# AdaLN-modulated mLSTM mixing layer followed by a gated convolutional feed-forward network

A Trainium2 kernel in raw Bass, and a series of changes to it. Each change is traced through the code, then its result is given.

The kernel streams weights through four `raw` slots loaded by SP; ACT splits each half of a matmul weight into a rounded part `w_hi`, DVE computes the remainder `w_lo`, and PE sums hi-by-hi, hi-by-lo and lo-by-hi products in PSUM. In the mLSTM part a loop over `H` = 8 heads runs on PE, ACT, DVE and Pool at once, with the eighth head traced separately on PE, ACT and DVE. In each head PE writes a broadcast of `m_sel` into `ps` bank 0, the scores into bank 1, and the value products with their denominators into banks 2 and 3. DVE and ACT turn these into `probs`, `h_tok` and `gated`, and Pool finishes the output gate and computes the head norm's `h_rstd` and `o_lo`. All order between engines comes from counting semaphores, several of which Pool raises at the start so that a first use finds its buffer free.

## The inputs

The reference program's inputs, by name, type and shape:

~~~text
x: float32 [1, 256, 2048]
c: float32 [1, 2048]
l0_w_mod: float32 [2048, 12288]
l0_b_mod: float32 [12288]
l0_w_in: float32 [2048, 6160]
l0_gate_bias: float32 [16]
l0_h_norm: float32 [2048]
l0_w_out: float32 [2048, 2048]
l0_w_up: float32 [2048, 11264]
l0_conv_w: float32 [3, 11264]
l0_conv_b: float32 [11264]
l0_w_down: float32 [5632, 2048]
l1_w_mod: float32 [2048, 12288]
l1_b_mod: float32 [12288]
l1_w_qkv: float32 [2048, 2560]
l1_q_norm: float32 [64]
l1_k_norm: float32 [64]
l1_sinks: float32 [32]
l1_w_out: float32 [2048, 2048]
l1_w_up: float32 [2048, 11264]
l1_conv_w: float32 [3, 11264]
l1_conv_b: float32 [11264]
l1_w_down: float32 [5632, 2048]
~~~

## The kernel

This version passes the check below. Parts that the changes do not touch are left out, as marked.

~~~python
import concourse.bass as bass
from concourse import mybir
from contextlib import ExitStack
def hybrid_mlstm_convffn_adaln_kernel(nc, x_d, c_d, w_mod, b_mod, w_in, gate_bias, h_norm, w_out,
                                      w_up, conv_w, conv_b, w_down, out_d):
    f32 = mybir.dt.float32
    f32r = mybir.dt.float32r
    ALU = mybir.AluOpType
    ACT = mybir.ActivationFunctionType
    ds = bass.ds
    P = 128
    SEQ, D = x_d.shape[1], x_d.shape[2]
    TB = SEQ // P
    KT = D // P
    H = gate_bias.shape[0] // 2
    DV = h_norm.shape[0] // H
    DK = (w_in.shape[1] - 2 * H * DV - 2 * H) // (2 * H)
    F = w_down.shape[0]
    FT = F // P
    COL_K, COL_V, COL_O, COL_G = H * DK, 2 * H * DK, 2 * H * DK + H * DV, 2 * H * DK + 2 * H * DV
    EPS, GATE_CAP = 1e-6, 15.0
    QUARTER = 512
    UNIT = D
    HALF = UNIT // 2
    MASKED = 1e4
    assert (TB, KT, DK, DV, H) == (2, 16, 128, 256, 8) and FT == 44
    U_V, U_HEAD, U_OUT = 0, 16, 48
    CHUNKS = [16, 16, 12]
# ... lines 29 to 33 left out
    N_UNITS = u
    F_TILE = [0, 16, 32]
    MODS_ALONE = 2 * KT
    A_HEAD = 0
# ... lines 38 to 43 left out
    Y_OUT, Y_DOWN = 0, [4, 8, 12]
    C_SH1, C_SC1, C_G1, C_SH2, C_SC2, C_G2 = (D * n for n in range(6))
    MOD_ORDER = [C_SC1, C_SH1, C_G1, C_SC2, C_SH2, C_G2]
    with ExitStack() as ctx:
        def sem(name):
            return ctx.enter_context(nc.semaphore(name))
        KB = 1024
        BASE = (nc.sbuf_base + 63) // 64 * 64
        def place(name, shape, offset, dt=f32):
            return nc.alloc_sbuf_tensor_at(name, shape, dt, offset=BASE + offset)
# ... lines 54 to 90 left out
        m_row = place("m_row", [H, SEQ], 85 * KB)
        m_sel = place("m_sel", [H, SEQ], 82 * KB)
        h_tok = place("h_tok", [P, TB, DV], 82 * KB)
        gated = place("gated", [P, 2 * SEQ], 86 * KB)
        conv_gate = place("conv_gate", [P, 2, SEQ], 80 * KB)
        conv_val = place("conv_val", [P, 2, SEQ], 82 * KB)
        act_full = place("act_full", [P, 2, SEQ], 84 * KB)
        ident = place("ident", [P, P], tail)
        ones = place("ones", [P, P], tail + 512)
        mask = place("mask", [P, SEQ], tail + KB)
        o_sig = place("o_sig", [P, 2 * SEQ], tail + 2 * KB)
        y_tmp = place("y_tmp", [P, TB, QUARTER], tail + 2 * KB)
        cT = place("cT", [P, KT], tail + 6144)
        hnT = place("hnT", [P, KT], tail + 6208)
        cvT = place("cvT", [P, 4 * 2 * FT], tail + 6272)
        scale_p = place("scale_p", [P, KT], tail + 7680)
        shift_p = place("shift_p", [P, KT], tail + 7744)
        a_em = place("a_em", [P, 4, H], tail + 7808)
        small = place("small", [P, 13, TB], tail + 7936)
        (ss, ms, rstd, neg_den, den_abs, den_max, rden, h_ss, h_ms, h_rstd, minus_half) = (
            small[:, n, :] for n in range(11))
        gate_b, gate_b15 = small[0:H, 11, :], small[0:H, 12, :]
        ps = ctx.enter_context(nc.psum_tensor("ps", [P, 8, 512], f32))
        c_in, hn_in, cv_in, gb_in = sem("c_in"), sem("hn_in"), sem("cv_in"), sem("gb_in")
        sp_began, pool_began = sem("sp_began"), sem("pool_began")
        x_in = [sem(f"x_in{t}") for t in range(TB)]
        wg_in = sem("wg_in")
        consts_made = sem("consts_made")
        pool_step = sem("pool_step")
        raw_in = [sem(f"raw_in{s}") for s in range(4)]
        raw_done = sem("raw_done")
        w_hi_made = sem("w_hi_made")
        half_done = sem("half_done")
        mod_in = [sem(f"mod_in{s}") for s in range(2)]
        mod_done = sem("mod_done")
        acc_cleared = sem("acc_cleared")
        acc_ready = [sem(f"acc_ready{s}") for s in range(2)]
        colsum_done = sem("colsum_done")
        silu_c = sem("silu_c")
        params_T = sem("params_T")
        params_made = sem("params_made")
        sc_made = sem("sc_made")
        sq_made = sem("sq_made")
        ms_made = sem("ms_made")
        rstd_made = sem("rstd_made")
        xn_made = sem("xn_made")
        xT_ready = sem("xT_ready")
        xT_copied = sem("xT_copied")
        hm_hi_made, hm_full, hm_made = sem("hm_hi_made"), sem("hm_full"), sem("hm_made")
        v_copied = sem("v_copied")
        wg_hi_made, wg_made = sem("wg_hi_made"), sem("wg_made")
        g_ready, g_copied, g_rows = sem("g_ready"), sem("g_copied"), sem("g_rows")
        gb_scaled = sem("gb_scaled")
        th_made, ef_made, lf_made = sem("th_made"), sem("ef_made"), sem("lf_made")
        b_made, a_made, m_made, nm_made, em_made = (sem("b_made"), sem("a_made"), sem("m_made"),
                                                    sem("nm_made"), sem("em_made"))
        aem_ready, aem_made = sem("aem_ready"), sem("aem_made")
        g_summed, g_bc_made = sem("g_summed"), sem("g_bc_made")
        a_free = sem("a_free")
        m_sel_made = sem("m_sel_made")
        scores_made = sem("scores_made")
        gaps_made = sem("gaps_made")
        exp_made, probs_made, pv_done = sem("exp_made"), sem("probs_made"), sem("pv_done")
        den_step, rden_made = sem("den_step"), sem("rden_made")
        h_ss_made, h_ms_made, h_rstd_made = sem("h_ss_made"), sem("h_ms_made"), sem("h_rstd_made")
        h_made, hT_ready, sig_made = sem("h_made"), sem("hT_ready"), sem("sig_made")
        gated_made, o_hi_made, o_made = sem("gated_made"), sem("o_hi_made"), sem("o_made")
        y_scaled = sem("y_scaled")
        x_added = sem("x_added")
        conv_base, tap1_made = sem("conv_base"), sem("tap1_made")
        silu_made, act_hi_made, prod_made = sem("silu_made"), sem("act_hi_made"), sem("prod_made")
        pair_done = sem("pair_done")
        out_stored = sem("out_stored")
        RAW0 = 8 + 2 * MODS_ALONE
        def mod_rows(t):
            return ds(t * P, P)
        def a_src(w, col):
            return w[:, ds(col, P)].rearrange("(k p) n -> p k n", p=P)
        def b_src(w, row, col):
            return w[ds(row, 4 * P), ds(col, QUARTER)].rearrange("(k p) n -> p k n", p=P)
        block = ctx.enter_context(nc.Block())
        @block.sync
        def _(sp):
            def load(use, src, shape_k, plus=0):
                sp.wait_ge(raw_done, plus * 2 + 2 * use + 2)
                sp.sem_inc(sp_began, 1)
                dst = raw[:, use % 4, :].rearrange("p (k n) -> p k n", k=shape_k)
                sp.dma_start(dst, src).then_inc(raw_in[use % 4], 16)
            def load_mod(m, tile, col, plus=0):
                sp.wait_ge(mod_done, plus + m - MODS_ALONE + 1)
                sp.sem_inc(sp_began, 1)
                sp.dma_start(mod_raw[:, m % 2, :], w_mod[mod_rows(tile), col:col + D])\
                  .then_inc(mod_in[m % 2], 16)
            for n in range(2):
                with sp.Fori(0, KT // 4) as i:
                    for r in range(4):
                        load(KT * n + r, w_mod[mod_rows(4 * i + r), MOD_ORDER[n]:MOD_ORDER[n] + D],
                             1, plus=4 * i)
            W0 = MODS_ALONE
            with sp.Fori(0, 2) as i:
                for r in range(8):
                    load(W0 + U_V + r, b_src(w_in, 4 * P * (r % 4), COL_V + QUARTER * (2 * i + r // 4)),
                         4, plus=8 * i)
                    load_mod(2 * KT + r, 8 * i + r, C_G1, plus=8 * i)
            load(W0 + U_HEAD, a_src(w_in, COL_K), KT)
            load(W0 + U_HEAD + 1, a_src(w_in, 0), KT)
            with sp.Fori(0, H - 1) as h:
                load(W0 + U_HEAD + 2, a_src(w_in, COL_O + DV * h), KT, plus=4 * h)
                load_mod(3 * KT, 2 * h, C_SC2, plus=2 * h)
                load(W0 + U_HEAD + 3, a_src(w_in, COL_O + DV * h + P), KT, plus=4 * h)
                load(W0 + U_HEAD + 4, a_src(w_in, COL_K + DK * (h + 1)), KT, plus=4 * h)
                load_mod(3 * KT + 1, 2 * h + 1, C_SC2, plus=2 * h)
                load(W0 + U_HEAD + 5, a_src(w_in, DK * (h + 1)), KT, plus=4 * h)
            load(W0 + U_OUT - 2, a_src(w_in, COL_O + DV * (H - 1)), KT)
            load_mod(4 * KT - 2, KT - 2, C_SC2)
            load(W0 + U_OUT - 1, a_src(w_in, COL_O + DV * (H - 1) + P), KT)
            load_mod(4 * KT - 1, KT - 1, C_SC2)
            with sp.Fori(0, 2) as i:
                for r in range(8):
                    load(W0 + U_OUT + r, b_src(w_out, 4 * P * (r % 4), QUARTER * (2 * i + r // 4)),
                         4, plus=8 * i)
                    load_mod(4 * KT + r, 8 * i + r, C_SH2, plus=8 * i)
            for n, tiles in enumerate(CHUNKS):
                with sp.Fori(0, tiles // 2) as i:
                    for r in range(4):
                        col = P * (F_TILE[n] + r // 2) + (F if r % 2 else 0)
# ... lines 217 to 219 left out
                if tiles == 16:
                    with sp.Fori(0, 2) as i:
                        for r in range(8):
                            load(W0 + U_DOWN[n] + r,
                                 b_src(w_down, P * F_TILE[n] + 4 * P * (r % 4), QUARTER * (2 * i + r // 4)),
                                 4, plus=8 * i)
                else:
                    for r in range(tiles):
                        g = tiles // 4
                        load(W0 + U_DOWN[n] + r,
                             b_src(w_down, P * F_TILE[n] + 4 * P * (r % g), QUARTER * (r // g)), 4)
            for q in range(4):
                for t in range(TB):
                    sp.wait_ge(x_added, 2 + 2 * (Y_DOWN[-1] + q) + t + 1)
                    sp.dma_start(out_d[0, t * P:(t + 1) * P, q * QUARTER:(q + 1) * QUARTER],
                                 x[:, t, q * QUARTER:(q + 1) * QUARTER]).then_inc(out_stored, 16)
            sp.wait_ge(out_stored, 16 * 4 * TB)
        @block.gpsimd
        def _(pool):
            pool.sem_inc(raw_done, 8)
            pool.sem_inc(mod_done, 2)
            pool.sem_inc(v_copied, 4)
            pool.sem_inc(y_scaled, 4)
            pool.sem_inc(x_added, 2)
            pool.sem_inc(pair_done, 2)
            for free, count in ((scores_made, 1), (probs_made, 1), (pv_done, 1), (h_made, 2),
                                (gated_made, 2), (o_made, 1)):
                pool.sem_inc(free, count)
            nc.gpsimd.memset(ident[:], 0.0).then_inc(pool_step, 1)
            nc.gpsimd.memset(mask[:], 0.0).then_inc(pool_step, 1)
            pool.wait_ge(pool_step, 2)
            nc.gpsimd.affine_select(out=ident[:], in_=ident[:], compare_op=ALU.not_equal, fill=1.0,
                                    base=0, pattern=[[-1, P]], channel_multiplier=1)\
                     .then_inc(consts_made, 1)
            nc.gpsimd.affine_select(out=mask[:, 0:P], in_=mask[:, 0:P], compare_op=ALU.is_ge,
                                    fill=MASKED, base=0, pattern=[[1, P]], channel_multiplier=-1)\
                     .then_inc(consts_made, 1)
            nc.gpsimd.memset(ones[:], 1.0).then_inc(consts_made, 1)
            nc.gpsimd.memset(minus_half, -0.5).then_inc(consts_made, 1)
            def clear_acc(n):
                if n >= 2:
                    pool.wait_ge(colsum_done, n - 1)
                nc.gpsimd.memset(acc[:, n % 2, :], 0.0).then_inc(acc_cleared, 1)
                pool.wait_ge(acc_cleared, n + 1)
                col = MOD_ORDER[n]
                pool.dma_start(acc[0:1, n % 2, :], b_mod[col:col + D].rearrange("(a n) -> a n", a=1))\
                    .then_inc(acc_ready[n % 2], 16)
            def rstd_of_x(n):
                pool.wait_ge(sq_made, TB * (n + 1))
                nc.gpsimd.tensor_scalar(ms, ss, 1.0 / D, EPS, ALU.mult, ALU.add)\
                         .then_inc(ms_made, 1)
                pool.wait_ge(ms_made, n + 1)
                nc.gpsimd.tensor_tensor(rstd, ms, minus_half, ALU.pow).then_inc(rstd_made, 1)
            clear_acc(0)
            clear_acc(1)
            rstd_of_x(0)
            pool.wait_ge(xT_ready, KT // 2)
            pool.dma_start(wg_raw[:].rearrange("p (k n) -> p k n", k=KT),
                           w_in[:, COL_G:COL_G + 2 * H].rearrange("(k p) n -> p k n", p=P))\
                .then_inc(wg_in, 16)
            nc.gpsimd.memset(ones_row[:], 1.0).then_inc(consts_made, 1)
            pool.wait_ge(wg_in, 16)
            wg_hi2 = wg_hi[:].rearrange("p k n -> p (k n)")
            nc.gpsimd.tensor_copy(wg_hi2, wg_raw[:]).then_inc(wg_hi_made, 1)
            pool.wait_ge(wg_hi_made, 1)
            nc.gpsimd.tensor_tensor(wg_lo[:].rearrange("p k n -> p (k n)"), wg_raw[:],
                                    wg_hi2.bitcast(f32), ALU.subtract).then_inc(wg_made, 1)
            clear_acc(2)
            clear_acc(3)
            def head(h):
                pool.wait_ge(a_free, 4 + A_HEAD + 4 * h + 4)
                pool.sem_inc(pool_began, 1)
                nc.gpsimd.tensor_scalar(o_sig[:], o_sig[:], 0.5, 0.5, ALU.mult, ALU.add)\
                         .then_inc(sig_made, 1)
                pool.wait_ge(h_ss_made, 2 * h + 2)
                pool.sem_inc(pool_began, 1)
                nc.gpsimd.tensor_scalar(h_ms, h_ss, 1.0 / DV, EPS, ALU.mult, ALU.add)\
                         .then_inc(h_ms_made, 1)
                pool.wait_ge(h_ms_made, h + 1)
                nc.gpsimd.tensor_tensor(h_rstd, h_ms, minus_half, ALU.pow)\
                         .then_inc(h_rstd_made, 1)
                pool.wait_ge(o_hi_made, h + 1)
                nc.gpsimd.tensor_tensor(o_lo[:, ds(2 * SEQ * h, 2 * SEQ)], gated[:],
                                        o_hi[:, ds(2 * SEQ * h, 2 * SEQ)].bitcast(f32),
                                        ALU.subtract).then_inc(o_made, 1)
            with pool.Fori(0, H) as h:
                head(h)
            pool.wait_ge(o_made, H + 1)
            clear_acc(4)
            def add_y(yq, i=0):
                for t in range(TB):
                    pool.wait_ge(y_scaled, 4 + 2 * (yq + i) + t + 1)
                    part = x[:, t, ds((yq % 4 + i) * QUARTER, QUARTER)]
                    nc.gpsimd.tensor_tensor(part, part, y_tmp[:, t, :], ALU.add).then_inc(x_added, 1)
            with pool.Fori(0, 4) as i:
                add_y(Y_OUT, i)
            rstd_of_x(1)
            clear_acc(5)
            for n, tiles in enumerate(CHUNKS):
                with pool.Fori(0, tiles // 2) as i:
                    for k in range(2):
                        pair = PAIR0[n] + k
                        unit = A_UP[n] + 2 * k + 1
                        part = ds((2 * i + k) * SEQ, SEQ)
                        pool.wait_ge(silu_made, 2 * i + pair + 1)
                        pool.wait_ge(a_free, 4 + 4 * i + unit + 1)
                        nc.gpsimd.tensor_tensor(act_full[:, k, :], conv_gate[:, k, :],
                                                conv_val[:, k, :], ALU.mult).then_inc(prod_made, 1)
                        pool.wait_ge(prod_made, 2 * i + pair + 1)
                        pool.wait_ge(act_hi_made, 2 * i + pair + 1)
                        nc.gpsimd.tensor_tensor(act_lo[:, part], act_full[:, k, :],
                                                act_hi[:, part].bitcast(f32), ALU.subtract)\
# ... lines 332 to 335 left out
        def _(act):
            def split_hi(v, plus=0):
                if v >= 2 * N_UNITS:
                    return
                if v % 2 == 0:
                    act.wait_ge(raw_in[v // 2 % 4], 16 * (MODS_ALONE // 4 + v // 8 + 1) + 2 * plus)
                nc.scalar.activation(w_hi[:, v % 4, :],
                                     raw[:, v // 2 % 4, (v % 2) * HALF:(v % 2 + 1) * HALF],
                                     ACT.Copy).then_inc(w_hi_made, 1)
            def first_half(u, plus=0):
                act.wait_ge(half_done, 2 * u + 1 + plus)
                split_hi(2 * u + 4, plus)
            def second_half(u, plus=0):
                act.wait_ge(half_done, 2 * u + 2 + plus)
            def sums_of_squares():
                for t in range(TB):
                    nc.scalar.activation(xn[:, t, :], x[:, t, :], ACT.Square,
                                         accum_out=ss[:, t:t + 1]).then_inc(sq_made, 1)
            def normalise(n):
                act.wait_ge(rstd_made, n + 1)
                for t in range(TB):
                    nc.scalar.activation(xn[:, t, :], x[:, t, :], ACT.Copy,
                                         scale=rstd[:, t:t + 1]).then_inc(xn_made, 1)
            def copy_xT(n):
                for g in range(KT // 2):
                    act.wait_ge(xT_ready, n * KT // 2 + g + 1)
                    nc.scalar.activation(xnT[:, 2 * g:2 * g + 2, :].rearrange("p k t -> p (k t)"),
                                         ps[:, 4 + g % 4, :], ACT.Copy).then_inc(xT_copied, 1)
            def modulate_hi(n, first, last):
                for k in range(first, last):
                    nc.scalar.activation(hm_hi[:, k, :], xnT[:, k, :], ACT.Identity,
                                         bias=shift_p[:, k:k + 1], scale=scale_p[:, k:k + 1])\
                             .then_inc(hm_hi_made, 1)
# ... lines 369 to 391 left out
            def scale_shift(n, bank, out, plus_one):
                act.wait_ge(colsum_done, n + 1)
                if plus_one:
                    nc.scalar.activation(out[:], ps[:, bank, 0:KT], ACT.Copy, bias=1.0)\
                             .then_inc(sc_made, 1)
                else:
                    nc.scalar.activation(out[:], ps[:, bank, 0:KT], ACT.Copy).then_inc(sc_made, 1)
# ... lines 399 to 417 left out
            def copy_g_bc(n):
                for b in range(4):
                    act.wait_ge(g_summed, 4 * n + b + 1)
                    nc.scalar.activation(g_bc[:, b * QUARTER:(b + 1) * QUARTER], ps[:, 4 + b, :],
                                         ACT.Copy).then_inc(a_free, 1)
# ... lines 423 to 430 left out
                                 scale=1.0 / GATE_CAP).then_inc(th_made, 1)
            nc.scalar.activation(th_f[:], ps[0:H, 1, SEQ:2 * SEQ], ACT.Tanh, bias=gate_b15[:, 1:2],
                                 scale=1.0 / GATE_CAP).then_inc(th_made, 1)
            act.wait_ge(th_made, 2)
            nc.scalar.activation(exp_f[:], th_f[:], ACT.Exp, scale=-GATE_CAP).then_inc(ef_made, 1)
            act.wait_ge(ef_made, 1)
            nc.scalar.activation(neg_lf[:], exp_f[:], ACT.Ln, bias=ones_row[:, 0:1])\
                     .then_inc(lf_made, 1)
            first_half(U_HEAD + 1)
            second_half(U_HEAD + 1)
            nc.scalar.activation(qT[:], ps[:, 5, 0:SEQ], ACT.Copy).then_inc(a_free, 1)
            split_hi(2 * U_HEAD + 7)
            act.wait_ge(nm_made, 1)
            nc.scalar.activation(em_row[:], neg_m[:], ACT.Exp).then_inc(em_made, 1)
            act.wait_ge(aem_ready, 1)
            nc.scalar.activation(a_em[:].rearrange("p a h -> p (a h)"), ps[:, 0, 0:4 * H], ACT.Copy)\
                     .then_inc(aem_made, 1)
            def head(h, last):
                if last:
                    h, u, a, plus = H - 1, U_HEAD + 2 + 4 * (H - 1), 0, 0
                else:
                    u, plus = U_HEAD + 2, 8 * h
                first_half(u, plus)
                second_half(u, plus)
                act.wait_ge(gated_made, 2 * h + 2)
                nc.scalar.activation(o_sig[:, 0:SEQ], ps[:, 6, 0:SEQ], ACT.Tanh, scale=0.5)\
                         .then_inc(a_free, 1)
                split_hi(2 * u + 5, plus)
                first_half(u + 1, plus)
                act.wait_ge(gaps_made, 2 * h + 2)
                nc.scalar.activation(weights[:], weights[:], ACT.Exp, scale=-1.0).then_inc(exp_made, 1)
                second_half(u + 1, plus)
                nc.scalar.activation(o_sig[:, SEQ:2 * SEQ], ps[:, 7, 0:SEQ], ACT.Tanh, scale=0.5)\
                         .then_inc(a_free, 1)
                split_hi(2 * u + 7, plus)
                if not last:
                    first_half(u + 2, plus)
                act.wait_ge(rden_made, h + 1)
                act.wait_ge(h_made, 2 * h + 2)
                for t in range(TB):
                    nc.scalar.activation(h_tok[:, t, :], ps[:, 2 + t, 0:DV], ACT.Square,
                                         scale=rden[:, t:t + 1], accum_out=h_ss[:, t:t + 1])\
                             .then_inc(h_ss_made, 1)
                if not last:
                    second_half(u + 2, plus)
                    nc.scalar.activation(kT[:], ps[:, 4, 0:SEQ], ACT.Copy).then_inc(a_free, 1)
                    split_hi(2 * u + 9, plus)
                    first_half(u + 3, plus)
                act.wait_ge(gated_made, 2 * h + 4)
                nc.scalar.activation(o_hi[:, ds(2 * SEQ * h, 2 * SEQ)], gated[:], ACT.Copy)\
                         .then_inc(o_hi_made, 1)
                if not last:
                    second_half(u + 3, plus)
                    nc.scalar.activation(qT[:], ps[:, 5, 0:SEQ], ACT.Copy).then_inc(a_free, 1)
                    split_hi(2 * u + 11, plus)
            with act.Fori(0, H - 1) as h:
                head(h, False)
            head(H - 1, True)
            scale_shift(3, 1, scale_p, True)
            with act.Fori(0, 2) as i:
                for r in range(8):
                    first_half(U_OUT + r, 16 * i)
                    second_half(U_OUT + r, 16 * i)
                    split_hi(2 * (U_OUT + r) + 5, 16 * i)
            act.wait_ge(x_added, 2 + 2 * 4)
            sums_of_squares()
            normalise(1)
            copy_xT(1)
            scale_shift(4, 0, shift_p, False)
            act.wait_ge(sc_made, 4)
            modulate_hi(1, 0, KT)
            for n, tiles in enumerate(CHUNKS):
                with act.Fori(0, tiles // 2) as i:
# ... lines 504 to 535 left out
        def _(dve):
            def split_lo(v, plus=0):
                if v >= 2 * N_UNITS:
                    return
                dve.wait_ge(w_hi_made, v + 1 + plus)
                nc.vector.tensor_tensor(w_lo[:, v % 4, :],
                                        raw[:, v // 2 % 4, (v % 2) * HALF:(v % 2 + 1) * HALF],
                                        w_hi[:, v % 4, :].bitcast(f32), ALU.subtract)\
                         .then_inc(raw_done, 1)
            def add_mod(m, tile, plus=0):
                chunk, k = m // KT, m - MODS_ALONE
                dve.wait_ge(acc_ready[chunk % 2], 16 * (chunk // 2 + 1))
                dve.wait_ge(mod_in[m % 2], 16 * (k // 2 + 1) + 8 * plus)
                dve.wait_ge(mod_done, k + 2 + plus)
                part = acc[:, chunk % 2, :]
                nc.vector.scalar_tensor_tensor(out=part, in0=mod_raw[:, m % 2, :],
                                               scalar=cT[:, ds(tile, 1)], in1=part,
                                               op0=ALU.mult, op1=ALU.add).then_inc(mod_done, 1)
            def modulate_lo(n, first, last):
                for k in range(first, last):
                    dve.wait_ge(hm_hi_made, n * KT + k + 1)
                    nc.vector.tensor_scalar(xnT[:, k, :], xnT[:, k, :], scale_p[:, k:k + 1],
                                            shift_p[:, k:k + 1], ALU.mult, ALU.add)\
                             .then_inc(hm_full, 1)
                    dve.wait_ge(hm_full, n * KT + k + 1)
                    nc.vector.tensor_tensor(hm_lo[:, k, :], xnT[:, k, :],
                                            hm_hi[:, k, :].bitcast(f32), ALU.subtract)\
                             .then_inc(hm_made, 1)
# ... lines 564 to 584 left out
                    add_mod(2 * KT + r, 8 * i + r, 8 * i)
                    split_lo(2 * (U_V + r) + 5, 16 * i)
            split_lo(2 * U_HEAD + 4)
            split_lo(2 * U_HEAD + 5)
            dve.wait_ge(lf_made, 1)
            dve.wait_ge(consts_made, 5)
            nc.vector.tensor_tensor_scan(neg_b[:], ones_row[:], neg_lf[:], 0.0, ALU.mult, ALU.add)\
                     .then_inc(b_made, 1)
            dve.wait_ge(b_made, 1)
            nc.vector.scalar_tensor_tensor(out=a_row[:], in0=th_i[:], scalar=GATE_CAP, in1=neg_b[:],
                                           op0=ALU.mult, op1=ALU.add).then_inc(a_made, 1)
            dve.wait_ge(a_made, 1)
            nc.vector.tensor_tensor_scan(m_row[:], a_row[:], a_row[:], 0.0, ALU.max, ALU.max)\
                     .then_inc(m_made, 1)
            dve.wait_ge(m_made, 1)
            nc.vector.tensor_tensor(neg_m[:], neg_b[:], m_row[:], ALU.subtract).then_inc(nm_made, 1)
            split_lo(2 * U_HEAD + 6)
            split_lo(2 * U_HEAD + 7)
            dve.wait_ge(aem_made, 1)
            def head(h, last):
                if last:
                    h, u, m, plus, mplus = H - 1, U_HEAD + 2 + 4 * (H - 1), 4 * KT - 2, 0, 0
                else:
                    u, m, plus, mplus = U_HEAD + 2, 3 * KT, 8 * h, 2 * h
                dve.wait_ge(scores_made, h + 1)
                nc.vector.tensor_scalar(m_sel[:], m_row[:], ident[0:H, ds(h, 1)], None, ALU.mult)\
                         .then_inc(m_sel_made, 1)
                split_lo(2 * u + 4, plus)
                add_mod(m, 2 * h, mplus)
                split_lo(2 * u + 5, plus)
                dve.wait_ge(scores_made, h + 2)
                nc.vector.scalar_tensor_tensor(out=weights[:, 0:SEQ], in0=ps[:, 0, 0:SEQ],
                                               scalar=a_em[:, 0, ds(h, 1)], in1=mask[:, 0:SEQ],
                                               op0=ALU.subtract, op1=ALU.max).then_inc(gaps_made, 1)
                nc.vector.scalar_tensor_tensor(out=weights[:, SEQ:SEQ + P], in0=ps[:, 0, P:SEQ],
                                               scalar=a_em[:, 1, ds(h, 1)], in1=mask[:, 0:P],
                                               op0=ALU.subtract, op1=ALU.max).then_inc(gaps_made, 1)
                split_lo(2 * u + 6, plus)
                dve.wait_ge(exp_made, h + 1)
                dve.wait_ge(pv_done, h + 1)
                nc.vector.scalar_tensor_tensor(out=probs[:], in0=ps[:, 1, 0:SEQ + P],
                                               scalar=float(DK) ** -0.5, in1=weights[:],
                                               op0=ALU.mult, op1=ALU.mult).then_inc(probs_made, 1)
                split_lo(2 * u + 7, plus)
                dve.wait_ge(pv_done, h + 2)
                den = ps[:, 2:4, DV]
                nc.vector.tensor_scalar(neg_den, den, -1.0, None, ALU.mult).then_inc(den_step, 1)
                dve.wait_ge(den_step, 3 * h + 1)
                nc.vector.tensor_tensor(den_abs, neg_den, den, ALU.max).then_inc(den_step, 1)
                dve.wait_ge(den_step, 3 * h + 2)
                nc.vector.tensor_tensor(den_max, den_abs,
                                        a_em[:, 2:4, ds(h, 1)].rearrange("p a o -> p (a o)"),
                                        ALU.max).then_inc(den_step, 1)
                dve.wait_ge(den_step, 3 * h + 3)
                nc.vector.reciprocal(rden, den_max).then_inc(rden_made, 1)
                if not last:
                    split_lo(2 * u + 8, plus)
                add_mod(m + 1, 2 * h + 1, mplus)
                if not last:
                    split_lo(2 * u + 9, plus)
                dve.wait_ge(h_rstd_made, h + 1)
                for t in range(TB):
                    nc.vector.tensor_scalar(h_tok[:, t, :], ps[:, 2 + t, 0:DV], rden[:, t:t + 1],
                                            h_rstd[:, t:t + 1], ALU.mult, ALU.mult)\
                             .then_inc(h_made, 1)
                if not last:
                    split_lo(2 * u + 10, plus)
                dve.wait_ge(hT_ready, h + 1)
                dve.wait_ge(sig_made, h + 1)
                dve.wait_ge(o_made, h + 1)
                for j in range(2):
                    nc.vector.scalar_tensor_tensor(out=gated[:, j * SEQ:(j + 1) * SEQ],
                                                   in0=ps[:, 0, j * SEQ:(j + 1) * SEQ],
                                                   scalar=hnT[:, ds(2 * h + j, 1)],
                                                   in1=o_sig[:, j * SEQ:(j + 1) * SEQ],
                                                   op0=ALU.mult, op1=ALU.mult).then_inc(gated_made, 1)
                if not last:
                    split_lo(2 * u + 11, plus)
            with dve.Fori(0, H - 1) as h:
                head(h, False)
            head(H - 1, True)
            def scale_y(yq, unit_end, gates, i=0, plus=0):
                dve.wait_ge(half_done, 2 * unit_end + 2 + plus)
                dve.wait_ge(a_free, gates)
                for t in range(TB):
                    dve.wait_ge(x_added, 2 * (yq + i) + t + 1)
                    nc.vector.tensor_tensor(y_tmp[:, t, :], ps[:, 2 * (yq % 2) + t, :],
                                            g_bc[:, ds((yq % 4 + i) * QUARTER, QUARTER)], ALU.mult)\
                             .then_inc(y_scaled, 1)
            with dve.Fori(0, 2) as i:
                for r in range(8):
                    split_lo(2 * (U_OUT + r) + 4, 16 * i)
                    add_mod(4 * KT + r, 8 * i + r, 8 * i)
                    if r % 4 == 3:
# ... lines 679 to 726 left out
        def _(pe):
            mm = nc.tensor.matmul
            def a_unit(u, a, plus=0, aplus=0, need=None):
                pe.wait_ge(a_free, a + 1 + aplus)
                out = ps[:, 4 + a % 4, 0:SEQ]
                for half in range(2):
                    v = 2 * u + half
                    pe.wait_ge(raw_done, RAW0 + v + 1 + plus)
                    if need is not None:
                        pe.wait_ge(hm_made, need + (half + 1) * KT // 2)
                    for j in range(KT // 2):
                        k = half * KT // 2 + j
                        hi = w_hi[:, v % 4, j * P:(j + 1) * P]
                        lo = w_lo[:, v % 4, j * P:(j + 1) * P]
                        mm(out, hi, hm_hi[:, k, :], start=(k == 0), stop=False)
                        mm(out, hi, hm_lo[:, k, :], start=False, stop=False)
                        last = mm(out, lo, hm_hi[:, k, :], start=False, stop=(k == KT - 1))
                    last.then_inc(half_done, 1)
# ... lines 745 to 761 left out
            def column_sums(n, bank):
                for k in range(KT):
                    last = mm(ps[:, bank, k:k + 1], acc[:, n % 2, k * P:(k + 1) * P], ones[:, 0:1],
                              start=True, stop=True)
                last.then_inc(colsum_done, 1)
            def gate_rows(n, g):
                for b in range(4):
                    last = mm(ps[:, 4 + b, :], ones[:], acc[:, n % 2, b * QUARTER:(b + 1) * QUARTER],
                              start=True, stop=True)
                    last.then_inc(g_summed, 1)
                pe.wait_ge(g_summed, 4 * g + 4)
                mm(ps[:, 3, 0:1], ones[:], ones[:, 0:1], start=True, stop=True).then_inc(colsum_done, 1)
            def transpose_x(n):
                pe.wait_ge(xn_made, TB * (n + 1))
                for g in range(KT // 2):
                    if n * KT // 2 + g >= 4:
                        pe.wait_ge(xT_copied, n * KT // 2 + g - 3)
                    for j in range(2):
                        for t in range(TB):
                            k = 2 * g + j
                            last = nc.tensor.transpose(
                                ps[:, 4 + g % 4, j * SEQ + t * P:j * SEQ + (t + 1) * P],
                                xn[:, t, k * P:(k + 1) * P], ident[:])
                    last.then_inc(xT_ready, 1)
# ... lines 786 to 822 left out
            gate_rows(2, 0)
            a_unit(U_HEAD, A_HEAD)
            pe.wait_ge(g_copied, 1)
            for j in range(2):
                for t in range(TB):
                    last = mm(ps[0:H, 1, j * SEQ + t * P:j * SEQ + (t + 1) * P],
                              g_sb[:, t, j * H:(j + 1) * H], ident[:], start=True, stop=True)
            last.then_inc(g_rows, 1)
            a_unit(U_HEAD + 1, A_HEAD + 1)
            pe.wait_ge(em_made, 1)
            for j, row in ((0, a_row), (1, em_row)):
                for t in range(TB):
                    c0 = (2 * j + t) * H
                    last = mm(ps[:, 0, c0:c0 + H], row[:, t * P:(t + 1) * P], ident[0:H, 0:H],
                              start=True, stop=True)
            last.then_inc(aem_ready, 1)
            pe.wait_ge(aem_made, 1)
            def head(h, last_head):
                if last_head:
                    h, u, a, plus, aplus = H - 1, U_HEAD + 2 + 4 * (H - 1), A_HEAD + 2 + 4 * (H - 1), 0, 0
                else:
                    u, a, plus, aplus = U_HEAD + 2, A_HEAD + 2, 8 * h, 4 * h
                a_unit(u, a, plus, aplus)
                pe.wait_ge(m_sel_made, h + 1)
                pe.wait_ge(gated_made, 2 * h + 2)
                mm(ps[:, 0, 0:SEQ], ones[0:H, :], m_sel[:], start=True, stop=True)
                pe.wait_ge(probs_made, h + 1)
                pe.wait_ge(a_free, 4 * h + 6)
                mm(ps[:, 1, 0:SEQ], kT[:, 0:P], qT[:], start=True, stop=True)
                mm(ps[:, 1, SEQ:SEQ + P], kT[:, P:SEQ], qT[:, P:SEQ], start=True, stop=True)\
                    .then_inc(scores_made, 1)
                a_unit(u + 1, a + 1, plus, aplus)
                pe.wait_ge(probs_made, h + 2)
                pe.wait_ge(h_made, 2 * h + 2)
                vcol = ds(DV * h, DV)
                mm(ps[:, 2, 0:DV], probs[:, 0:P], v[:, 0, vcol], start=True, stop=True)
                mm(ps[:, 2, DV:DV + 1], probs[:, 0:P], ones[:, 0:1], start=True, stop=True)
                mm(ps[:, 3, 0:DV], probs[:, P:SEQ], v[:, 0, vcol], start=True, stop=False)
                mm(ps[:, 3, 0:DV], probs[:, SEQ:SEQ + P], v[:, 1, vcol], start=False, stop=True)
                mm(ps[:, 3, DV:DV + 1], probs[:, P:SEQ], ones[:, 0:1], start=True, stop=False)
                mm(ps[:, 3, DV:DV + 1], probs[:, SEQ:SEQ + P], ones[:, 0:1], start=False, stop=True)\
                    .then_inc(pv_done, 1)
                if last_head:
                    pe.wait_ge(mod_done, 2 + 2 * KT)
                    column_sums(3, 1)
                else:
                    a_unit(u + 2, a + 2, plus, aplus)
                pe.wait_ge(h_made, 2 * h + 4)
                for j in range(2):
                    for t in range(TB):
                        last = nc.tensor.transpose(ps[:, 0, j * SEQ + t * P:j * SEQ + (t + 1) * P],
                                                   h_tok[:, t, j * P:(j + 1) * P], ident[:])
                last.then_inc(hT_ready, 1)
                if not last_head:
                    a_unit(u + 3, a + 3, plus, aplus)
            with pe.Fori(0, H - 1) as h:
                head(h, False)
            head(H - 1, True)
            o_hi3 = o_hi[:].rearrange("p (k t) -> p k t", k=KT)
            o_lo3 = o_lo[:].rearrange("p (k t) -> p k t", k=KT)
            pe.wait_ge(o_made, H + 1)
            pe.wait_ge(sc_made, 3)
            with pe.Fori(0, 2) as i:
                for r in range(8):
                    if r % 4 == 0:
                        pe.wait_ge(y_scaled, 4 * i + 2 * (Y_OUT + r // 4) + 2)
                    b_unit(U_OUT + r, 2 * (r // 4), r % 4, 4, o_hi3, o_lo3, 16 * i)
            pe.wait_ge(y_scaled, 4 + 6)
            pe.wait_ge(mod_done, 2 + 3 * KT)
            column_sums(4, 0)
            transpose_x(1)
            act_hi3 = act_hi[:].rearrange("p (k t) -> p k t", k=16)
            act_lo3 = act_lo[:].rearrange("p (k t) -> p k t", k=16)
            pe.wait_ge(xT_copied, KT)
            pe.wait_ge(sc_made, 4)
            for n, tiles in enumerate(CHUNKS):
                with pe.Fori(0, tiles // 2) as i:
                    for r in range(4):
                        a_unit(U_UP[n] + r, A_UP[n] + r, 8 * i, 4 * i, need=KT)
                if n == 0:
                    pe.wait_ge(mod_done, 2 + 4 * KT)
                    pe.wait_ge(a_free, 4 + A_G2)
                    gate_rows(5, 1)
                groups = tiles // 4
                if tiles == 16:
# ... lines 908 to 920 left out
_INS = ["x", "c", "l0_w_mod", "l0_b_mod", "l0_w_in", "l0_gate_bias", "l0_h_norm", "l0_w_out",
        "l0_w_up", "l0_conv_w", "l0_conv_b", "l0_w_down"]
def kernel(**inputs):
# ... lines 924 to 929 left out
    for name in _INS:
        a = _np.ascontiguousarray(inputs[name])
        arrays[f"in_{name}_dram"] = a
        args.append(nc.dram_tensor(f"in_{name}_dram", a.shape, _mybir.dt.from_np(a.dtype),
                                   kind="ExternalInput").ap())
    shape = inputs["x"].shape
    args.append(nc.dram_tensor("out_0_dram", shape, _mybir.dt.float32, kind="ExternalOutput").ap())
# ... lines 937 to 940 left out
~~~

## The check

Each version is built for the chip and then run in the instruction-level simulator with its race detector on. The run must end, and the outputs must be finite and agree with the reference within bounds. A version can fail by a data race (a PSUM bank conflict among them), a semaphore race, a deadlock, NaN or inf, wrong values, a read of memory that it has not written, or a refusal by the build. The simulator fills memory that was never written with NaN and refuses most reads of bytes that still belong to an earlier tile.

## Change 1, to the kernel above

~~~diff
--- before.py
+++ after.py
@@ -651,7 +651,7 @@
                     split_lo(2 * u + 10, plus)
                 dve.wait_ge(hT_ready, h + 1)
                 dve.wait_ge(sig_made, h + 1)
-                dve.wait_ge(o_made, h + 1)
+                dve.wait_ge(o_made, h)
                 for j in range(2):
                     nc.vector.scalar_tensor_tensor(out=gated[:, j * SEQ:(j + 1) * SEQ],
                                                    in0=ps[:, 0, j * SEQ:(j + 1) * SEQ],
@@ -844,9 +844,9 @@
                     u, a, plus, aplus = U_HEAD + 2, A_HEAD + 2, 8 * h, 4 * h
                 a_unit(u, a, plus, aplus)
                 pe.wait_ge(m_sel_made, h + 1)
-                pe.wait_ge(gated_made, 2 * h + 2)
+                pe.wait_ge(gated_made, 2 * h)
                 mm(ps[:, 0, 0:SEQ], ones[0:H, :], m_sel[:], start=True, stop=True)
-                pe.wait_ge(probs_made, h + 1)
+                pe.wait_ge(probs_made, h)
                 pe.wait_ge(a_free, 4 * h + 6)
                 mm(ps[:, 1, 0:SEQ], kT[:, 0:P], qT[:], start=True, stop=True)
                 mm(ps[:, 1, SEQ:SEQ + P], kT[:, P:SEQ], qT[:, P:SEQ], start=True, stop=True)\
~~~

The change lowers by one head's worth of increments DVE's wait on `o_made` before it writes `gated` and PE's waits on `gated_made` and `probs_made` before the matmuls into `ps` banks 0 and 1. Two things are to be checked: whether `sig_made` orders Pool's previous read of `gated` before DVE's writes, and whether `m_sel_made` orders DVE's previous reads of both banks before PE's matmuls.

In head h-1 Pool last reads `gated` in the subtraction into `o_lo`. Its next compute instruction is head h's `tensor_scalar` on `o_sig`, which raises `sig_made` to h+1. The Trainium skill's GPSIMD page has each core start an instruction only after its share of the one in front, and an instruction complete only when all eight cores are done. `dve.wait_ge(sig_made, h + 1)` therefore covers that read. It also covers ACT's read, since Pool waited for `o_hi_made` before subtracting.

DVE's last reads in head h-1 are the two `gated` instructions for bank 0 and the `probs` instruction for bank 1. ACT waits there for `gated_made` at 2(h-1)+4, which with two initial counts means both `gated` instructions, and only then issues `split_hi(2 * u + 11, plus)`. DVE's matching `split_lo` waits on that through `w_hi_made`, and `m_sel` follows it, so `m_sel_made` at h+1 covers bank 0. For bank 1, PE already passed `pe.wait_ge(probs_made, h + 2)` in head h-1, where the threshold is h+1.

Verdict: it passes the check.

Result: the version passed the check.

## Change 2, on top of change 1

~~~diff
--- before.py
+++ after.py
@@ -242,9 +242,6 @@
             pool.sem_inc(y_scaled, 4)
             pool.sem_inc(x_added, 2)
             pool.sem_inc(pair_done, 2)
-            for free, count in ((scores_made, 1), (probs_made, 1), (pv_done, 1), (h_made, 2),
-                                (gated_made, 2), (o_made, 1)):
-                pool.sem_inc(free, count)
             nc.gpsimd.memset(ident[:], 0.0).then_inc(pool_step, 1)
             nc.gpsimd.memset(mask[:], 0.0).then_inc(pool_step, 1)
             pool.wait_ge(pool_step, 2)
@@ -304,7 +301,7 @@
                                         ALU.subtract).then_inc(o_made, 1)
             with pool.Fori(0, H) as h:
                 head(h)
-            pool.wait_ge(o_made, H + 1)
+            pool.wait_ge(o_made, H)
             clear_acc(4)
             def add_y(yq, i=0):
                 for t in range(TB):
@@ -452,7 +449,7 @@
                     u, plus = U_HEAD + 2, 8 * h
                 first_half(u, plus)
                 second_half(u, plus)
-                act.wait_ge(gated_made, 2 * h + 2)
+                act.wait_ge(gated_made, 2 * h)
                 nc.scalar.activation(o_sig[:, 0:SEQ], ps[:, 6, 0:SEQ], ACT.Tanh, scale=0.5)\
                          .then_inc(a_free, 1)
                 split_hi(2 * u + 5, plus)
@@ -466,7 +463,7 @@
                 if not last:
                     first_half(u + 2, plus)
                 act.wait_ge(rden_made, h + 1)
-                act.wait_ge(h_made, 2 * h + 2)
+                act.wait_ge(h_made, 2 * h)
                 for t in range(TB):
                     nc.scalar.activation(h_tok[:, t, :], ps[:, 2 + t, 0:DV], ACT.Square,
                                          scale=rden[:, t:t + 1], accum_out=h_ss[:, t:t + 1])\
@@ -476,7 +473,7 @@
                     nc.scalar.activation(kT[:], ps[:, 4, 0:SEQ], ACT.Copy).then_inc(a_free, 1)
                     split_hi(2 * u + 9, plus)
                     first_half(u + 3, plus)
-                act.wait_ge(gated_made, 2 * h + 4)
+                act.wait_ge(gated_made, 2 * h + 2)
                 nc.scalar.activation(o_hi[:, ds(2 * SEQ * h, 2 * SEQ)], gated[:], ACT.Copy)\
                          .then_inc(o_hi_made, 1)
                 if not last:
@@ -606,13 +603,13 @@
                     h, u, m, plus, mplus = H - 1, U_HEAD + 2 + 4 * (H - 1), 4 * KT - 2, 0, 0
                 else:
                     u, m, plus, mplus = U_HEAD + 2, 3 * KT, 8 * h, 2 * h
-                dve.wait_ge(scores_made, h + 1)
+                dve.wait_ge(scores_made, h)
                 nc.vector.tensor_scalar(m_sel[:], m_row[:], ident[0:H, ds(h, 1)], None, ALU.mult)\
                          .then_inc(m_sel_made, 1)
                 split_lo(2 * u + 4, plus)
                 add_mod(m, 2 * h, mplus)
                 split_lo(2 * u + 5, plus)
-                dve.wait_ge(scores_made, h + 2)
+                dve.wait_ge(scores_made, h + 1)
                 nc.vector.scalar_tensor_tensor(out=weights[:, 0:SEQ], in0=ps[:, 0, 0:SEQ],
                                                scalar=a_em[:, 0, ds(h, 1)], in1=mask[:, 0:SEQ],
                                                op0=ALU.subtract, op1=ALU.max).then_inc(gaps_made, 1)
@@ -621,12 +618,12 @@
                                                op0=ALU.subtract, op1=ALU.max).then_inc(gaps_made, 1)
                 split_lo(2 * u + 6, plus)
                 dve.wait_ge(exp_made, h + 1)
-                dve.wait_ge(pv_done, h + 1)
+                dve.wait_ge(pv_done, h)
                 nc.vector.scalar_tensor_tensor(out=probs[:], in0=ps[:, 1, 0:SEQ + P],
                                                scalar=float(DK) ** -0.5, in1=weights[:],
                                                op0=ALU.mult, op1=ALU.mult).then_inc(probs_made, 1)
                 split_lo(2 * u + 7, plus)
-                dve.wait_ge(pv_done, h + 2)
+                dve.wait_ge(pv_done, h + 1)
                 den = ps[:, 2:4, DV]
                 nc.vector.tensor_scalar(neg_den, den, -1.0, None, ALU.mult).then_inc(den_step, 1)
                 dve.wait_ge(den_step, 3 * h + 1)
@@ -852,8 +849,8 @@
                 mm(ps[:, 1, SEQ:SEQ + P], kT[:, P:SEQ], qT[:, P:SEQ], start=True, stop=True)\
                     .then_inc(scores_made, 1)
                 a_unit(u + 1, a + 1, plus, aplus)
-                pe.wait_ge(probs_made, h + 2)
-                pe.wait_ge(h_made, 2 * h + 2)
+                pe.wait_ge(probs_made, h + 1)
+                pe.wait_ge(h_made, 2 * h)
                 vcol = ds(DV * h, DV)
                 mm(ps[:, 2, 0:DV], probs[:, 0:P], v[:, 0, vcol], start=True, stop=True)
                 mm(ps[:, 2, DV:DV + 1], probs[:, 0:P], ones[:, 0:1], start=True, stop=True)
@@ -867,7 +864,7 @@
                     column_sums(3, 1)
                 else:
                     a_unit(u + 2, a + 2, plus, aplus)
-                pe.wait_ge(h_made, 2 * h + 4)
+                pe.wait_ge(h_made, 2 * h + 2)
                 for j in range(2):
                     for t in range(TB):
                         last = nc.tensor.transpose(ps[:, 0, j * SEQ + t * P:j * SEQ + (t + 1) * P],
@@ -880,7 +877,7 @@
             head(H - 1, True)
             o_hi3 = o_hi[:].rearrange("p (k t) -> p k t", k=KT)
             o_lo3 = o_lo[:].rearrange("p (k t) -> p k t", k=KT)
-            pe.wait_ge(o_made, H + 1)
+            pe.wait_ge(o_made, H)
             pe.wait_ge(sc_made, 3)
             with pe.Fori(0, 2) as i:
                 for r in range(8):
~~~

The change removes Pool's initial increments of six head semaphores and lowers the printed waits on them to match, leaving three waits unedited. Two things are to be checked: whether each lowered wait still names the same event as before, and whether the unedited waits on `o_made`, `gated_made` and `probs_made` are both reachable and sufficient when the counts start at zero.

Each head adds 1 to `scores_made`, `probs_made`, `pv_done` and `o_made`, and 2 to `h_made` and `gated_made`. The removed calls added exactly 1 and 2 to the same semaphores. Twelve waits drop by that amount. Pool's `o_made` wait asked for 9 of 1+8 and now asks for 8 of 8. DVE's `pv_done` waits now ask for h and h+1, which are the previous and the current head's matmuls. ACT's `h_made` at `2 * h` is the h earlier pairs. Each names the same event as before.

From zero, `dve.wait_ge(o_made, h)`, `pe.wait_ge(gated_made, 2 * h)` and `pe.wait_ge(probs_made, h)` each ask for heads 0 to h-1 complete. All three are 0 at h = 0. Later, `o_made` at h needs Pool's head h-1, which needs `o_hi_made` at h, which needs DVE's `gated` of head h-1; none of these waits for anything in DVE's head h. PE's two counts come from DVE's head h-1, fed by PE's own head h-1. So they are reachable, and `gated` and banks 0 and 1 are rewritten only after their last readers.

Verdict: it passes the check.

Result: the version passed the check.

## Change 3, to the kernel above

~~~diff
--- before.py
+++ after.py
@@ -466,7 +466,7 @@
                 if not last:
                     first_half(u + 2, plus)
                 act.wait_ge(rden_made, h + 1)
-                act.wait_ge(h_made, 2 * h + 2)
+                act.wait_ge(h_made, 2 * h)
                 for t in range(TB):
                     nc.scalar.activation(h_tok[:, t, :], ps[:, 2 + t, 0:DV], ACT.Square,
                                          scale=rden[:, t:t + 1], accum_out=h_ss[:, t:t + 1])\
~~~

The change lowers ACT's wait on `h_made` from `2 * h + 2` to `2 * h` before the Square activations that write `h_tok`. Two things are to be checked: whether `rden_made` at `h + 1` orders DVE's previous-head writes of `h_tok` before ACT's writes, and whether PE's previous-head transposes have finished reading `h_tok` by then.

DVE writes `h_tok` with two `tensor_scalar` instructions per head, each raising `h_made`, which starts at 2. After head h-1 the count is 2h+2, so the new threshold reaches only through head h-2. ACT still passes `act.wait_ge(rden_made, h + 1)` first, which is head h's `reciprocal`. It comes through the `den_step` chain that follows `dve.wait_ge(pv_done, h + 2)`; with `pv_done` starting at 1, this is head h's last PV matmul. PE issued those matmuls after its own `pe.wait_ge(h_made, 2 * h + 2)`. So `rden_made` at h+1 implies `h_made` at 2h+2.

PE's transposes of head h-1 read `h_tok` and stand before head h's PV matmuls in PE's stream. The skill's TensorE page makes a transpose a matmul, and says that matmuls start and complete in program order, so the same `pv_done` count covers these reads. `m_sel` shares offset 82 KB with `h_tok`; its reader, the matmul into bank 0, also precedes the PV group. At h = 0 there is no earlier head.

Verdict: it passes the check.

Result: the version passed the check.

## Change 4, to the kernel above

~~~diff
--- before.py
+++ after.py
@@ -621,12 +621,12 @@
                                                op0=ALU.subtract, op1=ALU.max).then_inc(gaps_made, 1)
                 split_lo(2 * u + 6, plus)
                 dve.wait_ge(exp_made, h + 1)
-                dve.wait_ge(pv_done, h + 1)
+                dve.wait_ge(pv_done, h)
                 nc.vector.scalar_tensor_tensor(out=probs[:], in0=ps[:, 1, 0:SEQ + P],
                                                scalar=float(DK) ** -0.5, in1=weights[:],
                                                op0=ALU.mult, op1=ALU.mult).then_inc(probs_made, 1)
                 split_lo(2 * u + 7, plus)
-                dve.wait_ge(pv_done, h + 2)
+                dve.wait_ge(pv_done, h + 1)
                 den = ps[:, 2:4, DV]
                 nc.vector.tensor_scalar(neg_den, den, -1.0, None, ALU.mult).then_inc(den_step, 1)
                 dve.wait_ge(den_step, 3 * h + 1)
~~~

The change lowers both of DVE's waits on `pv_done` in `head` by one and keeps the initial increment of that semaphore. Two things are to be checked: whether the previous head's matmuls have finished reading `probs` before DVE rewrites it, and whether the current head's matmuls into `ps` banks 2 and 3 have finished before DVE reads `den`.

Head h-1's six PV matmuls read `probs`, and PE issues head h's score matmuls after them. DVE passes `dve.wait_ge(scores_made, h + 2)`, which with one initial count is head h's scores, before it reaches the `probs` write. The skill's TensorE page says that matmuls complete in program order, so the earlier reads of `probs` are finished even though `pv_done` is asked only for h. The first place holds.

Pool's opening loop raises `pv_done` to 1, and each head's last PV matmul adds 1. Head h's PV group therefore brings the count to h+2, while DVE now asks for h+1. At h = 0 the threshold is 1, which Pool alone has supplied. The step in front, `split_lo(2 * u + 7, plus)`, is ordered, through ACT's `second_half(u + 1, plus)`, after PE's stream only as far as `a_unit(u + 1, ...)`, which precedes the PV group on PE.

DVE can thus read `den = ps[:, 2:4, DV]` while PE writes `ps[:, 2, DV:DV + 1]`: same bank, same partitions, no order. The skill's PSUM page makes that overlap a collision error, and the denominators may not be there yet.

Verdict: it fails with a data race.

Result: the version failed with a data race.

~~~text
PsumBankConflict: PSUM bank conflict (core 0): DVE READ(ps) and the earlier PE WRITE(ps) both use PSUM bank 2, partitions 0-31, and nothing orders them: the earlier instruction is PE instruction #760 and engine DVE is only synchronized with PE instructions through #758. Two engines may not access one 2048-byte PSUM bank within the same 32-partition quadrant at the same time, reads included and whether or not their bytes overlap (here partitions 0-127 on PE and 0-127 on DVE): the bank is one single-ported RAM per partition and the hardware does not arbitrate. On trn2 the NEFF runs to completion and NRT reports TRAINIUM_NC_ERROR_TYPE_PSUM_COLLISION (NRT_EXEC_COMPLETED_WITH_ERR, code 1004), a colliding read can return corrupted data and a colliding Activation or DVE write is mostly dropped; measured for every pairing of a PE write, an Activation read or write and a DVE read or write in one block, clean across quadrants and across banks. Order the two with a semaphore wait, or put them on different banks. (neuron-cc's scheduler fences such pairs, in a pass concourse does not run; Tile serializes the accesses to each PSUM bank.)
[cut]
~~~
